# A change to a kernel

A Trainium2 kernel in raw Bass. Each change is traced through the code before it is run; then its result is given, and at the end why.

## The inputs

From the reference program:

~~~python
D_MODEL = 1024
BATCH = 1
SEQ = 256
DEPTH = 2
GRID_W = 64
CTX_LEN = 256
H_M = 4
DH_M = 128
M_W = H_M * DH_M
H_A = 8
H_KV = 2
DH_A = 64
A_Q = H_A * DH_A
A_KV = H_KV * DH_A
GQA_GROUP = H_A // H_KV
WINDOW = 128
WIN_BLOCK = 128
ROPE_THETA = 10000.0
AB_WIDTHS = (M_W, M_W, M_W, M_W, 4 * H_M, A_Q, A_KV, A_KV)
MIX_W = M_W + A_Q
H_C = 4
DK_C = 128
DV_C = 256
C_K = H_C * DK_C
C_V = H_C * DV_C
GATE_RANK = 16
GATE_TAU = 16.0
C_WIDTHS = (C_K, C_K, C_V, C_V, 2 * GATE_RANK)
CHUNK = 64
N_KEYS = 128
N_EXPERTS = N_KEYS * N_KEYS
PEER_HEADS = 8
PEER_TOPK = 16
PEER_KEY_DIM = 256
PEER_HALF = PEER_KEY_DIM // 2
PEER_CHUNK = 128
N_EVEN = (DEPTH + 1) // 2
N_ODD = DEPTH // 2
DEEPNORM_ALPHA = (2 * DEPTH) ** 0.25
DEEPNORM_BETA = (8 * DEPTH) ** -0.25
LN_EPS = 1e-5
DEPTH_2 = 1
EPS = 1e-6
CONV_WIDTH = 4
N_BRANCHES = 3
GMLP_WIDTH = D_MODEL
GMLP_GROUPS = 8
GMLP_GROUP_DIM = GMLP_WIDTH // GMLP_GROUPS
GMLP_CHUNK = 128
LRU_WIDTH = D_MODEL
LRU_HEADS = 8
LRU_C = 8.0
def setup_inputs(seed=0):
    out = dict(first_inputs(seed))
    for name, value in second_inputs(seed + 1).items():
        if name != "x":
            out[name + "_2"] = value
    return out
def setup_inputs(seed=0):
    import zlib
    import numpy as np
    out = dict(_drawn_inputs(seed))
    spreads = {}
    factors = {'b_mod': 4.77,
     'ab_norm_w': 8.0,
     'ab_sink': 8.0,
     'gla_gate_up': 3.091,
     'gla_norm_w': 8.0,
     'peer_wq': 5.851,
     'peer_keys': 5.783,
     'peer_u': 6.449,
     'peer_v': 5.739,
     'lru_b_r_2': 8.0,
     'lru_b_i_2': 7.497,
     'gmlp_ln_g_2': 2.722,
     'gmlp_ln_b_2': 3.053}
    for name, (base, spread) in spreads.items():
        noise = np.random.default_rng([zlib.crc32(name.encode()), seed]).standard_normal(out[name].shape)
        drawn = base * np.exp(spread * noise) if base else spread * noise
        out[name] = __import__('jax').numpy.asarray(drawn.astype(out[name].dtype))
    for name, factor in factors.items():
        out[name] = (out[name] * factor).astype(out[name].dtype)
    return out
~~~

## The kernel

This version passes the check below. Parts that the changes do not touch are left out, as marked.

~~~python
import math
from contextlib import ExitStack, contextmanager
import numpy as np
import concourse.bass as bass
from concourse import mybir
from concourse.alu_op_type import AluOpType as ALU
F32 = mybir.dt.float32
U32 = mybir.dt.uint32
ACT = mybir.ActivationFunctionType
AX_X = mybir.AxisListType.X
P = 128
D = 1024
KC = D // P
SEQ = 256
CTX = 256
TOK = CTX + SEQ
TT = TOK // P
BANK = 512
DEPTH = 2
# ... lines 20 to 26 left out
class Stage:
    def __init__(self, nc, name, ctx):
        self.nc, self.name, self.ctx, self.sems = nc, name, ctx, []
    def sem(self, name):
        s = self.ctx.enter_context(self.nc.semaphore(f"{self.name}_{name}"))
        self.sems.append(s)
        return s
    def sb(self, name, shape, dt=F32):
        return self.ctx.enter_context(self.nc.sbuf_tensor(f"{self.name}_{name}", shape, dt))
    def ps(self, name, shape, dt=F32):
        return self.ctx.enter_context(self.nc.psum_tensor(f"{self.name}_{name}", shape, dt))
@contextmanager
def stage(nc, name):
    with ExitStack() as ctx:
        st = Stage(nc, name, ctx)
        yield st
        for s in st.sems:
            nc.gpsimd.sem_clear(s)
        nc.all_engine_barrier()
class Link:
    def __init__(self, eng, sem, base=0):
        self.eng, self.sem, self.n = eng, sem, base
    def __call__(self, ins):
        self.n = self.n + 1
        ins.then_inc(self.sem, 1)
        self.eng.wait_ge(self.sem, self.n)
class Weights:
    def __init__(self, nc, ctx, plan):
        self.slots = ctx.enter_context(nc.sbuf_tensor("weight_slots", [P, 2, KC, BANK], F32))
        self.loaded = [ctx.enter_context(nc.semaphore(f"weights_loaded{s}")) for s in range(2)]
        self.plan = plan
        self.at = 0
        self.n = 0
    def tiles(self, entry):
        _, w, n_cols, kb = entry
        rows = w.rearrange("(b k p) n -> b p k n", p=P, k=KC)
        return [(rows[b], n0, min(BANK, n_cols - n0)) for n0 in range(0, n_cols, BANK) for b in range(kb)]
    def ahead(self, i):
        at = self.at
# ... lines 66 to 72 left out
    def load(self, sp, i, n0=None):
# ... lines 74 to 76 left out
        rows, first, width = tile
        slot = (self.n + i) % 2
        sp.dma_start(self.slots[:, slot, :, 0:width], rows[:, :, ds(first if n0 is None else n0, width)]).then_inc(self.loaded[slot], 16)
    def begin(self, sp):
        if self.plan[self.at] is None:
            self.at += 1
        for i in range(2):
            self.load(sp, i)
# ... lines 85 to 98 stand in the diff
    else:
        flat = out.rearrange("p m n -> p (m n)")
    per_bank = BANK // n_tok if feature else 1
    n_banks = 4 // per_bank if feature else len(tiles)
    def groups(width):
        if feature:
            return [(f, P, n_tok, f // per_bank, f % per_bank * n_tok) for f in range(width // P)]
        return [(m, size, width, m, 0) for m, (_, size) in enumerate(tiles)]
    def where(n0, g, size):
        if feature:
            return ds((n0 // P + g) * n_tok if isinstance(n0, int) else n0 * n_tok // P + g * n_tok, size)
        return ds(g * n_cols + n0, size)
    both = func is None and len(groups(BANK)) > 1 and side is None
    with stage(nc, name) as st:
        acc = st.ps("acc", [P, 2, n_banks, BANK])
        mm_done = st.sem("mm_done")
# ... lines 115 to 120 stand in the diff
                parts[at][engine](eng)
        def multiply(pe, i, width, turn, half, b, t):
            slot = (weights.n + i) % 2 if isinstance(i, int) else (weights.n + half) % 2
            pe.wait_ge(weights.loaded[slot], weights.count(i if isinstance(i, int) else half, turn))
            if b == 0:
                pe.wait_ge(act_out, t + 1)
                if both:
                    pe.wait_ge(dve_out, t + 1)
            todo = groups(width)
            for g, rows, cols, bank, col in todo:
                for k in range(KC):
# ... lines 132 to 136 left out
                    last = nc.tensor.matmul(acc[0:rows, half, bank, col:col + cols], lhs, rhs,
                                            start=(b == 0 and k == 0), stop=(b == kb - 1 and k == KC - 1))
                if g == todo[-1][0]:
                    last.then_inc(mm_done, 1)
                if side:
                    do("tensor", pe, (t * kb + b) * len(todo) + g)
        def empty(eng, mine, n_steps, n0, width, half, dve, tile):
            eng.wait_ge(mm_done, n_steps + 2)
# ... lines 145 to 151 stand in the diff
                    dst = flat[0:rows, where(n0, g, cols)]
                if dve:
                    ins = nc.vector.tensor_copy(dst, src)
                else:
                    ins = nc.scalar.activation(dst, src, func or ACT.Copy)
                if i == len(todo) - 1:
# ... lines 158 to 169 left out
        with nc.Block() as block:
            @block.sync
            def _(sp):
# ... lines 173 to 178 left out
                if looped:
                    with sp.Fori(0, looped) as i:
                        for s in range(2):
                            sp.wait_ge(mm_done, i * 2 + (s + 3))
                            weights.load(sp, s + 2, i * (2 * BANK) + (s + 2) * BANK)
                for i in range(2 * looped, steps):
                    sp.wait_ge(mm_done, i + 3)
# ... lines 186 to 190 left out
            def _(pe):
                pe.sem_inc(mm_done, 2)
                def one(t, n0, width, half, turn):
                    for b in range(kb):
                        i = t * kb + b
                        multiply(pe, i, width, i // 2 if isinstance(i, int) else turn, half, b, t)
                run(pe, one)
                for at in range(steps * len(groups(BANK)), len(parts)):
                    do("tensor", pe, at)
# ... lines 200 to 212 left out
            def _(dve):
                dve.sem_inc(dve_out, 2)
                if both:
                    run(dve, lambda t, n0, width, half, turn: empty(dve, dve_out, t * kb + kb, n0, width, half, True, t))
                for at in range(len(parts)):
                    do("vector", dve, at)
    weights.n += steps
    weights.at += 1
def stage_transpose(nc, name, ident, src, dst, tiles, chunks, mod=None, x=None, make=None):
    with stage(nc, name) as st:
        loaded = st.sem("loaded")
# ... lines 224 to 226 left out
        chain = st.sem("chain")
        ps = st.ps("turned", [P, 4, 4, P])
        rows = st.sb("rows", [P, 4, D]) if mod else None
        per = min(4, chunks)
        quads = [(m, q) for m in range(len(tiles)) for q in range(chunks // per)]
        with nc.Block() as block:
            if mod:
                @block.vector
                def _(dve):
                    link = Link(dve, chain)
                    dve.wait_ge(loaded, 32 * len(mod))
                    for i, (ms, _, _) in enumerate(mod):
                        for m in ms:
                            link(nc.vector.tensor_tensor(src[:, m, :], x[:, m, :], rows[:, 2 * i, :], ALU.mult))
                            nc.vector.tensor_tensor(src[:, m, :], src[:, m, :], rows[:, 2 * i + 1, :], ALU.add).then_inc(made, 1)
            if make:
                @block.vector
                def _(dve):
                    link = Link(dve, chain)
                    for i in range(len(tiles)):
                        make(link, i).then_inc(made, 1)
# ... lines 248 to 259 left out
            def _(act):
                for i, (_, scale, shift) in enumerate(mod or []):
                    act.dma_start(rows[:, 2 * i, :], scale.partition_broadcast(P)).then_inc(loaded, 16)
                    act.dma_start(rows[:, 2 * i + 1, :], shift.partition_broadcast(P)).then_inc(loaded, 16)
                for i, (m, q) in enumerate(quads):
                    act.wait_ge(turned, i + 1)
                    nc.scalar.activation(dst[:, per * q:per * q + per, m * P:(m + 1) * P], ps[:, i % 4, 0:per, :], ACT.Copy).then_inc(emptied, 1)
def turn_parts(nc, st, ident, src, dst, tiles, chunks, banks=2, ready=None, per_part=2):
    per = min(4, chunks)
    turned, emptied = st.sem("turn_done"), st.sem("turn_emptied")
    ps = st.ps("turn", [P, banks, 4, P])
# ... lines 271 to 283 left out
        def scalar(act):
            for i in range(lo, hi):
                m, q = quads[i]
                act.wait_ge(turned, i + 1)
                nc.scalar.activation(dst[:, per * q:per * q + per, m * P:(m + 1) * P], ps[:, i % banks, 0:per, :], ACT.Copy).then_inc(emptied, 1)
# ... lines 289 to 293 left out
        planned, _, n, _ = weights.plan[weights.at]
        assert planned == name, (planned, name)
        self.nc, self.weights, self.silu_c, self.banks = nc, weights, silu_c, banks
        self.tiles = n // BANK
        self.bias, self.mod_rows, self.first = bias, mod_rows, first
        self.bias_sb = st.sb("mod_bias", [2, 2, BANK])
        self.rows = st.sb("mod_rows", [2, 2, BANK])
        self.used, self.taken = st.sem("mod_used"), st.sem("mod_taken")
# ... lines 302 to 357 left out
        cols = st.sb("cols", [P, KC, 2])
        loaded = st.sem("loaded")
        with nc.Block() as block:
            @block.sync
            def _(sp):
                sp.dma_start(cols[:, :, 0], c.rearrange("a (k p) -> p (a k)", p=P), allow_slow_non_contiguous=True).then_inc(loaded, 16)
                sp.dma_start(cols[:, :, 1], c_ctx.rearrange("(k p) -> p k", p=P), allow_slow_non_contiguous=True).then_inc(loaded, 16)
                weights.begin(sp)
            @block.scalar
            def _(act):
                act.wait_ge(loaded, 32)
                nc.scalar.activation(silu_c[:, :, :], cols[:, :, :], ACT.Silu)
def stage_first_modulation(nc, weights, silu_c, bias, mod_rows, pairs):
    with stage(nc, "mod0") as st:
        loaded = st.sem("loaded")
        ps = st.ps("mod", [P, 2, BANK])
# ... lines 374 to 376 left out
            def _(sp):
                for dst, src in pairs:
                    sp.dma_start(dst, src).then_inc(loaded, 16)
                mod.sync(sp)
                sp.wait_ge(loaded, 16 * len(pairs))
            @block.tensor
            def _(pe):
                mod.tensor(pe, 0, 1)
            @block.vector
            def _(dve):
                mod.vector(dve, 0, 1)
    mod.done()
class NormRows:
    def __init__(self, sb, name, gates, ln, mods=()):
# ... lines 391 to 396 left out
        self.weight, self.bias = self.buffer[:, n, :], self.buffer[:, n + 1, :]
        self.mod = {m: (self.buffer[:, n + 2 + 2 * i, :], self.buffer[:, n + 3 + 2 * i, :]) for i, (ms, _, _) in enumerate(mods) for m in ms}
        self.there = False
    def load(self, eng, sem, mod_sem=None):
        for i, (dst, src) in enumerate(self.pairs):
            eng.dma_start(dst, src).then_inc(mod_sem if mod_sem is not None and i >= self.norm_rows else sem, 16)
def stage_residual_norm(nc, name, x, y, tiles, rows, weights=None, turn=None, keys=None, loads=()):
    with stage(nc, name) as st:
        loaded, chain, var_ready, std_ready = st.sem("loaded"), st.sem("chain"), st.sem("var_ready"), st.sem("std_ready")
# ... lines 406 to 410 left out
        ps = st.ps("turned", [P, 4, 4, P])
# ... lines 412 to 421 left out
        with nc.Block() as block:
            @block.sync
            def _(sp):
# ... lines 425 to 430 left out
                for dst, src, there in loads:
                    sp.dma_start(dst, src).then_inc(there, 16)
            @block.vector
            def _(dve):
# ... lines 435 to 437 left out
                def sums(i):
# ... lines 439 to 441 left out
                    nc.vector.bn_stats(stats[:, 0, :], x[:, m, 0:BANK]).then_inc(chain, 1)
# ... lines 443 to 445 left out
                    nc.vector.tensor_scalar(agg[:, i, 1:2], agg[:, i, 1:2], LN_EPS, None, ALU.add).then_inc(var_ready, 1)
                def normalise(i):
# ... lines 448 to 453 left out
                    if turn:
                        scale, shift = rows.mod[m]
# ... lines 456 to 458 left out
                        nc.vector.tensor_tensor(h[:, i, :], h[:, i, :], shift, ALU.add).then_inc(made, 1)
# ... lines 460 to 492 left out
H_M = 4
H_A, H_KV, DH_A = 8, 2, 64
GROUP = H_A // H_KV
M_W = H_M * P
A_Q = H_A * DH_A
A_KV = H_KV * DH_A
SEEN = [{0: [(1, 4)], 1: [(2, 4)], 2: [(3, 4)], 3: []},
        {0: [(2, 4)], 1: [(0, 1), (2, 4)], 2: [], 3: [(2, 3)]}]
def sources(d, t):
    return [s for s in range(TT) if s == t or any(a <= t < b for a, b in SEEN[d][s])]
# ... lines 503 to 590 stand in the diff
        e = st.sb("e", [P, TT, TOK])
        w = st.sb("w", [P, TT, TOK])
        den = st.sb("den", [P, TT])
        ps_s = st.ps("scores", [P, TT, BANK])
        ps_m = st.ps("m_bcast", [P, BANK])
        ps_o = st.ps("out", [P, 2, BANK])
        scored, m_sent, far_ready, e_ready, w_ready, out_done, out_taken, chain = (
            st.sem(x) for x in ("scored", "m_sent", "far_ready", "e_ready", "w_ready", "out_done", "out_taken", "chain"))
        units = [(h, d) for h in range(H_M) for d in range(2)]
# ... lines 600 to 603 left out
        with nc.Block() as block:
            @block.tensor
            def _(pe):
                for u, (h, d) in enumerate(units):
# ... lines 608 to 614 left out
                    nc.tensor.matmul(ps_m[:, :], sel[0:4, h, :], m_rows[:, d, :], start=True, stop=True).then_inc(m_sent, 1)
# ... lines 616 to 619 left out
                    for t in range(TT):
                        src = sources(d, t)
# ... lines 622 to 626 left out
            def _(act):
                for u, (h, d) in enumerate(units):
# ... lines 629 to 637 left out
                    last.then_inc(e_ready, 1)
            @block.sync
            def _(sp):
                mod.sync(sp)
            @block.vector
            def _(dve):
                link = Link(dve, chain)
                for u, (h, d) in enumerate(units):
                    dve.wait_ge(m_sent, u + 1)
                    if u:
                        dve.wait_ge(e_ready, u)
                    nc.vector.tensor_tensor(m_far[:, :], ps_m[:, :], far[:, d, :], ALU.add).then_inc(far_ready, 1)
                    dve.wait_ge(e_ready, u + 1)
# ... lines 651 to 653 left out
                    for s in range(TT):
                        for t0, t1 in [(s, s + 1)] + SEEN[d][s]:
                            sl = slice(t0 * P, t1 * P)
# ... lines 657 to 663 left out
                    link(nc.vector.tensor_tensor(den[:, :], den[:, :], g_cols[:, d, :, 1, h], ALU.max))
                    link(nc.vector.reciprocal(den[:, :], den[:, :]))
                    for t in range(TT):
                        o = hm[:, t, h * P:(h + 1) * P]
                        if d == 0:
                            link(nc.vector.tensor_scalar(o, out_ap(t, P), den[:, t:t + 1], None, ALU.mult))
                        else:
# ... lines 671 to 686 stand in the diff
    with stage(nc, "attn") as st:
        qr = st.sb("qr", [P, GROUP, H_KV, DH_A])
        kr = st.sb("kr", [P, H_KV, DH_A])
        t1, t2, t3, t4 = (st.sb(f"rot{i}", [P, heads, 32]) for i in range(4))
        qt = st.sb("qt", [P, GROUP, TOK])
        kt = st.sb("kt", [P, TOK])
# ... lines 693 to 703 left out
        loaded, rotated, turned, copied, scored, masked, max_ready, exped, p_turned, p_copied, out_done, out_taken, chain, achain = (
            st.sem(x) for x in names)
        units = [(m, kv, j) for m in range(TT) for kv in range(H_KV) for j in range(GROUP)]
# ... lines 707 to 711 left out
            def _(sp):
                sp.dma_start(sink_b[:, :], sink.partition_broadcast(P)).then_inc(loaded, 16)
                mod.sync(sp)
# ... lines 715 to 840 left out
        rows = st.sb("rows", [P, n])
# ... lines 842 to 844 left out
        loaded, chain, ss_ready, rs_ready, gated = (st.sem(x) for x in ("loaded", "chain", "ss_ready", "rs_ready", "gated"))
        with nc.Block() as block:
            @block.scalar
            def _(act):
                act.dma_start(rows[:, :], norm_w.partition_broadcast(P)).then_inc(loaded, 16)
                for i, m in enumerate(tiles):
                    act.wait_ge(ss_ready, i + 1)
                    nc.scalar.activation(rs[:, i, :], ss[:, i, :], ACT.Sqrt).then_inc(rs_ready, 1)
                for i, m in enumerate(tiles):
                    if gate is not None:
                        nc.scalar.activation(gate[:, m, :], gate[:, m, :], gate_func).then_inc(gated, 1)
# ... lines 856 to 876 left out
HEADS, TOPK, KEYS = 8, 16, 128
# ... lines 878 to 883 left out
    steps = n_groups * HEADS * group
# ... lines 885 to 890 left out
    units = [(0, lo, hi, half) for lo, hi in ((0, P), (P, n_tok)) for half in range(2)]
# ... lines 892 to 915 left out
        acc = st.ps("acc", [P, D])
# ... lines 917 to 935 left out
            def _(sp):
                for visit in range(2, visits):
                    sp.wait_ge(q_done, 2 * visit)
                    sp.dma_start(wq_slots[:, visit % 2, :, :], wq[visit % HEADS]).then_inc(wq_loaded[visit % 2], 16)
                for s in range(2):
                    sp.wait_ge(wq_loaded[s], wq_before + 16 * visits // 2)
# ... lines 942 to 1166 left out
H_C, DV_C, RANK = 4, 256, 16
# ... lines 1168 to 1172 left out
    units = [(h, d) for h in range(H_C) for d in range(2)]
# ... lines 1174 to 1178 left out
        bias = st.sb("bias", [P, 2, H_C])
# ... lines 1180 to 1190 left out
        ps_l = st.ps("logits", [P, 2, BANK])
# ... lines 1192 to 1203 left out
            def _(sp):
                sp.dma_start(wl[:, :, :], low_w.rearrange("(k p) n -> p k n", p=P)).then_inc(loaded, 16)
                sp.dma_start(up[:, :, :], gate_up.rearrange("d r n -> r d n")).then_inc(loaded, 16)
                for d in range(2):
                    sp.dma_start(bias[:, d, :], gate_b[d].rearrange("(h p) -> p h", p=P), allow_slow_non_contiguous=True).then_inc(loaded, 16)
                mod.sync(sp)
# ... lines 1210 to 1386 left out
LT = SEQ // P
GROUPS = 8
S_HEADS, S_DIM, S_GROUPS = 16, 64, 4
def norm_parts(st, x, off, w, b, eps):
    rows = st.sb("ln_rows", [P, 2, D])
# ... lines 1392 to 1394 left out
    loaded, chain, var_ready, std_ready, normed = (st.sem(f"ln_{n}") for n in ("loaded", "chain", "var_ready", "std_ready", "normed"))
    def sync(sp):
        sp.dma_start(rows[:, 0, :], w.partition_broadcast(P)).then_inc(loaded, 16)
        sp.dma_start(rows[:, 1, :], b.partition_broadcast(P)).then_inc(loaded, 16)
    def vector(dve):
        link = Link(dve, chain)
# ... lines 1401 to 1413 left out
    def scalar(act):
        for i in range(LT):
            act.wait_ge(var_ready, i + 1)
            st.nc.scalar.activation(std[:, i:i + 1], agg[:, i, 1:2], ACT.Sqrt).then_inc(std_ready, 1)
# ... lines 1418 to 1422 left out
    loaded, turned, masked, mixed, read, chain = (st.sem(f"mix_{n}") for n in ("loaded", "turned", "masked", "mixed", "read", "chain"))
    ps = st.ps("mix", [P, GROUPS, P])
    norm, normed = norm_parts(st, uv, D, ln_w, ln_b, EPS2)
    def sync(sp):
        sp.dma_start(w[:, 0, :].rearrange("t (g s) -> t g s", s=P), w_s.rearrange("g t s -> t g s")).then_inc(loaded, 16)
        sp.dma_start(b[:, :], b_s.rearrange("g t -> t g"), allow_slow_non_contiguous=True).then_inc(loaded, 16)
# ... lines 1429 to 1445 left out
        def vector(dve):
            dve.wait_ge(mixed, c + 1)
            o = ya[:, c, :].rearrange("p (g e) -> p g e", e=P)
            nc.vector.tensor_tensor(o, ps[:, :, :], b[:, :].unsqueeze(2).to_broadcast([P, GROUPS, P]), ALU.add).then_inc(read, 1)
            dve.wait_ge(read, c + 1)
            nc.vector.tensor_tensor(ya[:, c, :], ya[:, c, :], uv[:, c, 0:D], ALU.mult).then_inc(chain, 1)
        return {"tensor": tensor, "vector": vector}
    turns, _, _ = turn_parts(nc, st, ident, ya, ya_t, range(LT), KC, ready=lambda pe: pe.wait_ge(chain, LT))
# ... lines 1454 to 1458 left out
    loaded, chain, silu_done = (st.sem(f"{tag}_{n}") for n in ("loaded", "chain", "silu_done"))
    def sync(sp):
        for k in range(taps):
            sp.dma_start(wc[:, k, :], w[k].rearrange("(c p) -> p c", p=P), allow_slow_non_contiguous=True).then_inc(loaded, 16)
        sp.dma_start(bc[:, :], b.rearrange("(c p) -> p c", p=P), allow_slow_non_contiguous=True).then_inc(loaded, 16)
# ... lines 1464 to 1475 left out
    def scalar(act):
        act.wait_ge(chain, taps)
        nc.scalar.activation(out[:, :, :], out[:, :, :], ACT.Silu).then_inc(silu_done, 1)
# ... lines 1479 to 1483 left out
    cols = st.sb("cols", [P, 6, GROUPS])
# ... lines 1485 to 1488 left out
    ps = st.ps("gates", [P, 2, 2, SEQ])
    names = "loaded gated emptied ln_ready loga_ready tanh_ready a_ready root_in root_out chain achain".split()
    loaded, gated, emptied, ln_ready, loga_ready, tanh_ready, a_ready, root_in, root_out, chain, achain = (st.sem(n) for n in names)
    def sync(sp):
        sp.dma_start(wr[:, :, :], w_r.rearrange("h i j -> i h j")).then_inc(loaded, 16)
        sp.dma_start(wi[:, :, :], w_i.rearrange("h i j -> i h j")).then_inc(loaded, 16)
        for n, src in enumerate((b_r, b_i, lam)):
            sp.dma_start(cols[:, n, :], src.rearrange("(c p) -> p c", p=P), allow_slow_non_contiguous=True).then_inc(loaded, 16)
    def decay(act):
        link = Link(act, achain)
# ... lines 1499 to 1511 left out
        def scalar(act):
            for h in (h0, h0 + 1):
                act.wait_ge(gated, h + 1)
                nc.scalar.activation(r[:, h, :], ps[:, h % 2, 0, :], ACT.Sigmoid, bias=cols[:, 0, h:h + 1])
                nc.scalar.activation(i_t[:, h, :], ps[:, h % 2, 1, :], ACT.Sigmoid, bias=cols[:, 1, h:h + 1]).then_inc(emptied, 1)
        return {"tensor": tensor, "scalar": scalar}
    def powers(act):
        act.wait_ge(loga_ready, 1)
        nc.scalar.activation(th[:, :, :], r[:, :, :], ACT.Tanh).then_inc(tanh_ready, 1)
        act.wait_ge(tanh_ready, 1)
        nc.scalar.activation(r[:, :, :], r[:, :, :], ACT.Exp).then_inc(a_ready, 1)
# ... lines 1523 to 1526 left out
        link = Link(dve, chain)
# ... lines 1528 to 1566 left out
     mult_done, y_taken, chain, achain) = (st.sem(f"ssd_{n}") for n in names)
    dve_link = Link(nc.vector, chain)
    def sync(sp):
        sp.dma_start(wd[:, :, :], w_dt.rearrange("(k p) n -> p k n", p=P)).then_inc(loaded, 16)
        sp.dma_start(par[:, 0:1], dt_bias.rearrange("(h o) -> h o", o=1)).then_inc(loaded, 16)
        sp.dma_start(par[:, 1:2], a_log.rearrange("(h o) -> h o", o=1)).then_inc(loaded, 16)
        sp.dma_start(dsk[:, :], d_skip.partition_broadcast(P)).then_inc(loaded, 16)
# ... lines 1574 to 1579 left out
        link = Link(act, achain)
# ... lines 1581 to 1589 left out
        link = dve_link
# ... lines 1591 to 1604 left out
        link = dve_link
        dve.wait_ge(cols_done, 1)
        pc = ps_d[:, 256:256 + 4 * S_HEADS].rearrange("p (c n h) -> p c n h", n=2, h=S_HEADS)
# ... lines 1608 to 1664 left out
        before = [h for h in (2 * j - 2, 2 * j - 1) if h >= 0]
# ... lines 1666 to 1672 left out
        def scalar(act):
            if j == 0:
                act.wait_ge(xdt_ready, 1)
            for h in hs:
                head_scalar(act, h)
# ... lines 1678 to 1690 left out
def gate_parts(nc, st, g, b_gate, branches, out):
    rows = st.sb("gate_rows", [P, 3, D])
    loaded, biased, gated, chain = (st.sem(f"gate_{n}") for n in ("loaded", "biased", "gated", "chain"))
    link = Link(nc.vector, chain)
    order = [(c, i) for i in range(3) for c in range(LT)]
    def logits(c, i):
        return g[:, c, i * D:(i + 1) * D]
    def sync(sp):
        for i in range(3):
            sp.dma_start(rows[:, i, :], b_gate[i].partition_broadcast(P)).then_inc(loaded, 16)
    def bias(dve):
# ... lines 1702 to 1717 left out
def stage_rms(nc, name, x, g, out, ident, added=None, out_t=None, stored=None, loads=()):
    with stage(nc, name) as st:
# ... lines 1720 to 1722 left out
        loaded, chain, ss_ready, rs_ready, made, turned, emptied, out_stored = (
            st.sem(n) for n in ("loaded", "chain", "ss_ready", "rs_ready", "made", "turned", "emptied", "out_stored"))
        ps = st.ps("turned", [P, 4, 4, P])
        quads = [(m, q) for m in range(LT) for q in range(KC // 4)] if out_t is not None else []
        with nc.Block() as block:
            if loads or stored is not None:
                @block.sync
                def _(sp):
                    for dst, src in loads:
                        sp.dma_start(dst, src).then_inc(loaded, 16)
                    if stored is not None:
                        for m in range(LT):
                            sp.wait_ge(made, m + 1)
                            sp.dma_start(stored[:, m, :], out[:, m, :]).then_inc(out_stored, 16)
                        sp.wait_ge(out_stored, 16 * LT)
            @block.vector
            def _(dve):
                link = Link(dve, chain)
                for m in range(LT):
# ... lines 1742 to 1744 left out
                    nc.vector.tensor_scalar(ss[:, m:m + 1], ss[:, m:m + 1], 1.0 / D, EPS2, ALU.mult, ALU.add).then_inc(ss_ready, 1)
# ... lines 1746 to 1753 left out
                def _(pe):
                    for i, (m, q) in enumerate(quads):
                        pe.wait_ge(made, m + 1)
                        for k in range(4):
                            c = 4 * q + k
                            last = nc.tensor.transpose(ps[:, i, k, :], out[:, m, c * P:(c + 1) * P], ident)
                        last.then_inc(turned, 1)
            @block.scalar
            def _(act):
                for m in range(LT):
                    act.wait_ge(ss_ready, m + 1)
                    nc.scalar.activation(rs[:, m:m + 1], ss[:, m:m + 1], ACT.Sqrt).then_inc(rs_ready, 1)
                for i, (m, q) in enumerate(quads):
                    act.wait_ge(turned, i + 1)
                    nc.scalar.activation(out_t[:, 4 * q:4 * q + 4, m * P:(m + 1) * P], ps[:, i, :, :], ACT.Copy)
def stage_ops(nc, name, make):
    with stage(nc, name) as st:
        chain = st.sem("chain")
        with nc.Block() as block:
            @block.vector
            def _(dve):
                make(Link(dve, chain))
def weight_plan(a):
    plan = []
    def some(w, *parts):
        for name, at, n in parts:
            plan.append((name, w[:, at:at + n], n, 1))
    some(a["w_mod"][0], ("mod0_first", 0, 2 * D))
    qkv = 4 * M_W + 16
# ... lines 1783 to 1804 left out
def buffers(nc, ctx):
    return lambda name, shape, dt=F32: ctx.enter_context(nc.sbuf_tensor(name, shape, dt))
# ... lines 1807 to 1810 left out
def mixer_ab(nc, weights, consts, a, cat, h_t, y, mod0, mod1):
    w = a["ab_w_in"][0]
    tiles = token_tiles(TT)
    with ExitStack() as ctx:
        sb = buffers(nc, ctx)
        o = sb("ab_o", [P, TT, M_W])
        hm = sb("ab_hm", [P, TT, M_W])
        with ExitStack() as ctx2:
            sb = buffers(nc, ctx2)
            qk_t = y[:, :, :].rearrange("p m (a t) -> p (m a) t", t=TOK)
            v_aug = sb("ab_v_aug", [P, TT, H_M, P + 2])
# ... lines 1822 to 1835 stand in the diff
        stage_transpose(nc, "ab_turn", consts["ident"][:, :], cat, h_t, range(TT), KC)
def mixer_c(nc, weights, consts, a, h, h_t, y, mod1):
    w = a["gla_w_in"][0]
    ck, cv = H_C * P, H_C * DV_C
    scratch = [t[:, :, :].rearrange("p m (a t) -> p (m a) t", t=TOK) for t in (h, y)]
    with ExitStack() as ctx:
        sb = buffers(nc, ctx)
# ... lines 1843 to 1858 left out
def second_block(nc, weights, consts, a, x, hn, out):
    ident = consts["ident"][:, :]
    tiles = token_tiles(LT)
    w = a["w_in_2"][0]
    dt = 7 * D
    with ExitStack() as ctx:
        sb = buffers(nc, ctx)
        h_t = sb("b_h_t", [P, KC, SEQ])
# ... lines 1867 to 1869 left out
        with ExitStack() as ctx2:
            branches = [buffers(nc, ctx2)(f"b_branch{i}", [P, LT, D]) for i in range(3)]
            with ExitStack() as c:
                sb = buffers(nc, c)
                uv = sb("b_uv", [P, LT, 2 * D])
                with ExitStack() as c2:
# ... lines 1876 to 1878 left out
                    stage_linear(nc, "b_lg", weights, h_t, tiles, gate, feature=True, func=ACT.Gelu_apprx_tanh,
                                 side=lambda st: conv_parts(nc, st, "conv", xr, KC, a["lru_conv_w_2"][0], a["lru_conv_b_2"][0], xc, False)[0])
                    stage_linear(nc, "b_za", weights, h_t, tiles, uv, func=ACT.Gelu_apprx_tanh,
                                 side=lambda st: lru_parts(nc, st, xc, gate, a["lru_w_r_2"][0], a["lru_b_r_2"][0], a["lru_w_i_2"][0],
                                                           a["lru_b_i_2"][0], a["lru_lambda_2"][0], lambda pe: None))
                    stage_linear(nc, "b_wb", weights, gate, tiles, branches[1])
                with ExitStack() as c2:
# ... lines 1886 to 1889 left out
                    with ExitStack() as c3:
                        xr = buffers(nc, c3)("b_sxr", [P, 2 * KC, SEQ])
                        stage_linear(nc, "b_xbc", weights, h_t, tiles, xr, feature=True,
                                     side=lambda st: gmlp_parts(nc, st, uv, a["gmlp_ln_g_2"][0], a["gmlp_ln_b_2"][0], a["gmlp_w_s_2"][0],
                                                                a["gmlp_b_s_2"][0], ident, consts["sees"][:, 0, :], ya, ya_t))
                        stage_linear(nc, "b_z", weights, h_t, tiles, zs, func=ACT.Silu,
                                     side=lambda st: conv_parts(nc, st, "conv", xr, 2 * KC, a["ssd_conv_w_2"][0], a["ssd_conv_b_2"][0], xc, True)[0])
                    g = sb("b_g", [P, LT, 3 * D])
                    stage_linear(nc, "b_g", weights, h_t, tiles, g,
                                 side=lambda st: ssd_parts(nc, st, h_t, w[:, dt:dt + S_HEADS], a["ssd_dt_bias_2"][0], a["ssd_a_log_2"][0],
# ... lines 1900 to 1902 left out
                    stage_linear(nc, "b_wa", weights, ya_t, tiles, branches[0],
                                 side=lambda st: turn_parts(nc, st, ident, y, y_t, range(LT), KC)[0])
                    stage_linear(nc, "b_wc", weights, y_t, tiles, branches[2],
                                 side=lambda st: gate_parts(nc, st, g, a["b_gate_2"][0], branches, hn))
# ... lines 1907 to 1921 left out
def shape_constants():
# ... lines 1923 to 1932 left out
    sel = np.zeros((16, 16, P), np.float32)
# ... lines 1934 to 1944 left out
def build(nc, a, const_d, out):
# ... lines 1946 to 1953 left out
    with ExitStack() as ctx:
        sb = buffers(nc, ctx)
        consts = {k: sb(f"const_{k}", list(v.shape)) for k, v in const_d.items()}
        x = sb("x_tiles", [P, TT, D])
        weights = Weights(nc, ctx, weight_plan(a))
# ... lines 1959 to 1965 left out
        ident = consts["ident"][:, :]
# ... lines 1967 to 1969 left out
            h_t = sb("h_t", [P, KC, TOK])
# ... lines 1971 to 2012 left out
def kernel(**inputs):
# ... lines 2014 to 2020 left out
    wq = arrays["in_peer_wq"].reshape(DEPTH, KC, P, HEADS, 2 * P).transpose(0, 3, 2, 1, 4)
    arrays["query_weights"] = np.ascontiguousarray(wq)
    a["query_weights"] = nc.dram_tensor("query_weights", arrays["query_weights"].shape, F32, kind="ExternalInput").ap()
    for name, value in shape_constants().items():
        arrays[f"constant_{name}"] = value
        const_d[name] = nc.dram_tensor(f"constant_{name}", value.shape, F32, kind="ExternalInput").ap()
# ... lines 2027 to 2030 left out
~~~

## The check

Each version is built for the chip and then run in the instruction-level simulator with its race detector on. The run must end, and the outputs must be finite and agree with the reference within bounds. A version can fail by a data race, a semaphore race, a deadlock, NaN or inf, wrong values, a read of memory that it has not written, or a refusal by the build. The simulator fills memory that was never written with NaN and refuses most reads of bytes that still belong to an earlier tile.

## Change 1, to the kernel above

~~~diff
--- before.py
+++ after.py
@@ -85,14 +85,16 @@
     def count(self, i, turn):
         before = (self.n + 1 - (self.n + i) % 2) // 2
         return 16 * before + 16 * turn + 16
-def stage_linear(nc, name, weights, act_t, tiles, out, feature=False, func=None, side=None, rows=None):
+def stage_linear(nc, name, weights, act_t, tiles, out, feature=False, func=None, side=None, rows=None, by_head=None):
     planned, w, n_cols, kb = weights.plan[weights.at]
     assert planned == name, (planned, name)
     n_tok = tiles[-1][0] + tiles[-1][1]
     full, tail = divmod(n_cols, BANK)
     steps = len(weights.tiles(weights.plan[weights.at]))
-    by_tile = len(out.shape) == 4
-    if by_tile:
+    by_tile = len(out.shape) == 4 and by_head is None
+    if by_head:
+        flat = out
+    elif by_tile:
         flat = out
     elif feature:
         flat = out.rearrange("p f t -> p (f t)")
@@ -115,6 +117,7 @@
         act_out = st.sem("act_out")
         dve_out = st.sem("dve_out")
         rows_loaded = st.sem("rows_loaded")
+        st.acc = acc
         parts = side(st) if side else []
         def do(engine, eng, at):
             if at < len(parts) and engine in parts[at]:
@@ -145,7 +148,10 @@
             todo = [x for x in groups(width) if not both or x[3] % 2 == (1 if dve else 0)]
             for i, (g, rows, cols, bank, col) in enumerate(todo):
                 src = acc[0:rows, half, bank, col:col + cols]
-                if by_tile:
+                if by_head:
+                    heads = cols // by_head
+                    dst, src = flat[0:rows, g, n0 // by_head:n0 // by_head + heads, 0:by_head], src.rearrange("p (h e) -> p h e", e=by_head)
+                elif by_tile:
                     f = ds(tile * (BANK // P) + g, 1)
                     dst, src = flat[:, :, f, :].rearrange("p m o t -> p m (o t)"), src.rearrange("p (m t) -> p m t", t=P)
                 else:
@@ -503,88 +509,90 @@
 def reversed_time(ap2, seg):
     a = ap2[:, seg * SEQ:(seg + 1) * SEQ]
     return a[:, ::-1]
-def stage_gates(nc, act_t, w, gate_b, ident, sel, g_cols, m_rows):
-    with stage(nc, "gates") as st:
-        wg = st.sb("w", [P, KC, 16])
-        wq = st.sb("w_quadrants", [P, KC, 4, 32])
-        bias = st.sb("bias", [4, 4])
-        g = st.sb("g", [4, 4, TOK])
-        tmp = st.sb("tmp", [4, 2, TOK])
-        scan = st.sb("scan", [4, 2, 3, TOK])
-        zero_one = st.sb("zero_one", [4, 2, TOK])
-        mm = st.sb("mm", [4, 2, 2, TOK])
-        rows = st.sb("rows", [4, 2, 2, TOK])
-        ps = st.ps("ps", [P, BANK])
-        pc = st.ps("pc", [P, 2, TT, 2, 4])
-        loaded, mm_done, g_ready = st.sem("loaded"), st.sem("mm_done"), st.sem("g_ready")
-        ln_ready, chain, m_ready, e_ready, rows_ready, cols_done = (
-            st.sem(x) for x in ("ln_ready", "chain", "m_ready", "e_ready", "rows_ready", "cols_done"))
-        achain, spread = st.sem("achain"), st.sem("spread")
-        with nc.Block() as block:
-            @block.tensor
-            def _(pe):
-                pe.wait_ge(spread, 1)
-                for k in range(KC):
-                    last = nc.tensor.matmul(ps[:, :], wq[:, k, :, :].rearrange("p j c -> p (j c)"), act_t[:, k, 0:TOK],
-                                            start=(k == 0), stop=(k == KC - 1))
-                last.then_inc(mm_done, 1)
-                pe.wait_ge(rows_ready, 1)
-                for d in range(2):
-                    for m in range(TT):
-                        for y in range(2):
-                            last = nc.tensor.matmul(pc[:, d, m, y, :], rows[:, d, y, m * P:(m + 1) * P], ident[0:4, 0:4],
-                                                    start=True, stop=True)
-                last.then_inc(cols_done, 1)
-            @block.scalar
-            def _(act):
-                link = Link(act, achain)
-                act.dma_start(wg[:, :, :], w.rearrange("(k p) n -> p k n", p=P)).then_inc(loaded, 16)
-                act.dma_start(bias[:, :], gate_b.rearrange("d y h -> h (d y)"), allow_slow_non_contiguous=True).then_inc(loaded, 16)
-                act.wait_ge(mm_done, 1)
-                for j in range(4):
-                    link(nc.scalar.activation(g[:, j, :], ps[32 * j:32 * j + 4, :], ACT.Identity, bias=bias[:, j:j + 1]))
-                for d in range(2):
-                    link(nc.scalar.activation(tmp[:, d, :], g[:, 2 * d + 1, :], ACT.Abs))
-                    link(nc.scalar.activation(tmp[:, d, :], tmp[:, d, :], ACT.Exp, scale=-1.0))
-                    nc.scalar.activation(tmp[:, d, :], tmp[:, d, :], ACT.Ln, bias=1.0).then_inc(ln_ready, 1)
-                for d in range(2):
-                    act.wait_ge(m_ready, d + 1)
-                    nc.scalar.activation(mm[:, d, 1, :], mm[:, d, 1, :], ACT.Exp, scale=-1.0).then_inc(e_ready, 1)
-            @block.vector
-            def _(dve):
-                link = Link(dve, chain)
-                link(nc.vector.memset(wq[:, :, :, :].rearrange("p k j c -> p (k j c)"), 0.0))
-                dve.wait_ge(loaded, 32)
-                nc.vector.tensor_copy(wq[:, :, :, 0:4], wg[:, :, :].rearrange("p k (j c) -> p k j c", c=4)).then_inc(spread, 1)
-                link(nc.vector.memset(zero_one[:, 0, :], 0.0))
-                link(nc.vector.memset(zero_one[:, 1, :], 1.0))
-                for d in range(2):
-                    dve.wait_ge(ln_ready, d + 1)
-                    for seg in range(2):
-                        sl = slice(seg * SEQ, (seg + 1) * SEQ)
-                        src = (lambda ap: ap[:, sl]) if d == 0 else (lambda ap: reversed_time(ap, seg))
-                        last = nc.vector.scalar_tensor_tensor(scan[:, d, 0, sl], src(g[:, 2 * d + 1, :]), 0.0, src(tmp[:, d, :]), ALU.min, ALU.subtract)
-                    link(last)
-                    link(nc.vector.tensor_tensor_scan(scan[:, d, 1, :], zero_one[:, 1, :], scan[:, d, 0, :], 0.0, ALU.mult, ALU.add))
-                    for seg in range(2):
-                        sl = slice(seg * SEQ, (seg + 1) * SEQ)
-                        src = (lambda ap: ap[:, sl]) if d == 0 else (lambda ap: reversed_time(ap, seg))
-                        last = nc.vector.tensor_tensor(scan[:, d, 2, sl], src(g[:, 2 * d, :]), scan[:, d, 1, sl], ALU.subtract)
-                    link(last)
-                    link(nc.vector.tensor_tensor_scan(mm[:, d, 0, :], zero_one[:, 0, :], scan[:, d, 2, :], 0.0, ALU.add, ALU.max))
-                    nc.vector.tensor_tensor(mm[:, d, 1, :], mm[:, d, 0, :], scan[:, d, 1, :], ALU.add).then_inc(m_ready, 1)
-                for d in range(2):
-                    dve.wait_ge(e_ready, d + 1)
-                    for seg in range(2):
-                        sl = slice(seg * SEQ, (seg + 1) * SEQ)
-                        src = (lambda ap: ap[:, sl]) if d == 0 else (lambda ap: reversed_time(ap, seg))
-                        nc.vector.tensor_copy(rows[:, d, 0, sl], src(scan[:, d, 2, :]))
-                        nc.vector.tensor_copy(rows[:, d, 1, sl], src(mm[:, d, 1, :]))
-                        last = nc.vector.tensor_copy(m_rows[:, d, sl], src(mm[:, d, 0, :]))
-                last.then_inc(rows_ready, 1)
-                dve.wait_ge(cols_done, 1)
-                nc.vector.tensor_copy(g_cols[:, :, :, :, :].rearrange("p d m y h -> p (d m y h)"),
-                                      pc[:, :, :, :, :].rearrange("p d m y h -> p (d m y h)"))
+def gate_column_parts(nc, st, act_t, w, gate_b, ident, v_aug, g_cols, m_rows):
+    wg = st.sb("g_w", [P, KC, 16])
+    wq = st.sb("g_w_quadrants", [P, KC, 4, 32])
+    bias = st.sb("g_bias", [4, 4])
+    g = st.sb("g_logits", [4, 4, TOK])
+    tmp = st.sb("g_tmp", [4, 2, TOK])
+    scan = st.sb("g_scan", [4, 2, 3, TOK])
+    zero_one = st.sb("g_zero_one", [4, 2, TOK])
+    mm = st.sb("g_mm", [4, 2, 2, TOK])
+    rows = st.sb("g_rows", [P, TOK])
+    loaded, mm_done, ln_ready, chain, m_ready, e_ready, rows_ready, cols_done, achain, spread = (
+        st.sem(f"g_{x}") for x in "loaded mm_done ln_ready chain m_ready e_ready rows_ready cols_done achain spread".split())
+    ps = st.acc[:, 1, 0:2, BANK // 2:BANK]
+    pc = st.acc[:, 1, 2, BANK // 2:BANK // 2 + TT * 16].rearrange("p (m d y h) -> p m d y h", d=2, y=2, h=4)
+    units = ident[:, :].rearrange("p (i c) -> p i c", c=32)[:, :, 0:4]
+    def sync(sp):
+        sp.dma_start(wg[:, :, :], w.rearrange("(k p) n -> p k n", p=P)).then_inc(loaded, 16)
+        sp.dma_start(bias[:, :], gate_b.rearrange("d y h -> h (d y)"), allow_slow_non_contiguous=True).then_inc(loaded, 16)
+    def logits(pe):
+        pe.wait_ge(spread, 1)
+        for seg in range(2):
+            for k in range(KC):
+                last = nc.tensor.matmul(ps[:, seg, :], wq[:, k, :, :].rearrange("p j c -> p (j c)"), act_t[:, k, seg * SEQ:(seg + 1) * SEQ],
+                                        start=(k == 0), stop=(k == KC - 1))
+        last.then_inc(mm_done, 1)
+    def columns(pe):
+        pe.wait_ge(rows_ready, 1)
+        for m in range(TT):
+            last = nc.tensor.matmul(pc[:, m, :, :, :].rearrange("p d y h -> p (d y) h"), rows[:, m * P:(m + 1) * P], units, start=True, stop=True)
+        last.then_inc(cols_done, 1)
+    def scalar(act):
+        link = Link(act, achain)
+        act.wait_ge(mm_done, 1)
+        for j in range(4):
+            link(nc.scalar.activation(g[:, j, :].rearrange("p (s t) -> p s t", t=SEQ), ps[32 * j:32 * j + 4, :, :], ACT.Identity, bias=bias[:, j:j + 1]))
+        for d in range(2):
+            link(nc.scalar.activation(tmp[:, d, :], g[:, 2 * d + 1, :], ACT.Abs))
+        for d in range(2):
+            link(nc.scalar.activation(tmp[:, d, :], tmp[:, d, :], ACT.Exp, scale=-1.0))
+        for d in range(2):
+            nc.scalar.activation(tmp[:, d, :], tmp[:, d, :], ACT.Ln, bias=1.0).then_inc(ln_ready, 1)
+    def powers(act):
+        for d in range(2):
+            act.wait_ge(m_ready, d + 1)
+            nc.scalar.activation(mm[:, d, 1, :], mm[:, d, 1, :], ACT.Exp, scale=-1.0).then_inc(e_ready, 1)
+    def vector(dve):
+        link = Link(dve, chain)
+        link(nc.vector.memset(wq[:, :, :, :].rearrange("p k j c -> p (k j c)"), 0.0))
+        dve.wait_ge(loaded, 32)
+        nc.vector.tensor_copy(wq[:, :, :, 0:4], wg[:, :, :].rearrange("p k (j c) -> p k j c", c=4)).then_inc(spread, 1)
+        link(nc.vector.memset(zero_one[:, 0, :], 0.0))
+        link(nc.vector.memset(zero_one[:, 1, :], 1.0))
+        link(nc.vector.memset(rows[:, :], 0.0))
+        link(nc.vector.memset(v_aug[:, :, :, P:P + 1].rearrange("p m h o -> p (m h) o"), 1.0))
+        for d in range(2):
+            dve.wait_ge(ln_ready, d + 1)
+            for seg in range(2):
+                sl = slice(seg * SEQ, (seg + 1) * SEQ)
+                src = (lambda ap: ap[:, sl]) if d == 0 else (lambda ap: reversed_time(ap, seg))
+                last = nc.vector.scalar_tensor_tensor(scan[:, d, 0, sl], src(g[:, 2 * d + 1, :]), 0.0, src(tmp[:, d, :]), ALU.min, ALU.subtract)
+            link(last)
+            link(nc.vector.tensor_tensor_scan(scan[:, d, 1, :], zero_one[:, 1, :], scan[:, d, 0, :], 0.0, ALU.mult, ALU.add))
+            for seg in range(2):
+                sl = slice(seg * SEQ, (seg + 1) * SEQ)
+                src = (lambda ap: ap[:, sl]) if d == 0 else (lambda ap: reversed_time(ap, seg))
+                last = nc.vector.tensor_tensor(scan[:, d, 2, sl], src(g[:, 2 * d, :]), scan[:, d, 1, sl], ALU.subtract)
+            link(last)
+            link(nc.vector.tensor_tensor_scan(mm[:, d, 0, :], zero_one[:, 0, :], scan[:, d, 2, :], 0.0, ALU.add, ALU.max))
+            nc.vector.tensor_tensor(mm[:, d, 1, :], mm[:, d, 0, :], scan[:, d, 1, :], ALU.add).then_inc(m_ready, 1)
+        for d in range(2):
+            dve.wait_ge(e_ready, d + 1)
+            for seg in range(2):
+                sl = slice(seg * SEQ, (seg + 1) * SEQ)
+                src = (lambda ap: ap[:, sl]) if d == 0 else (lambda ap: reversed_time(ap, seg))
+                at = [32 * (2 * d + y) for y in range(2)]
+                nc.vector.tensor_copy(rows[at[0]:at[0] + 4, sl], src(scan[:, d, 2, :]))
+                nc.vector.tensor_copy(m_rows[:, d, sl], src(mm[:, d, 0, :]))
+                last = nc.vector.tensor_copy(rows[at[1]:at[1] + 4, sl], src(mm[:, d, 1, :]))
+        last.then_inc(rows_ready, 1)
+    def taken(dve):
+        dve.wait_ge(cols_done, 1)
+        nc.vector.tensor_copy(g_cols[:, :, :, :, :].rearrange("p d m y h -> p m d y h"), pc)
+    return [{"sync": sync, "tensor": logits, "scalar": scalar, "vector": vector}, {}, {}, {}, {"scalar": powers}, {}, {}, {},
+            {"tensor": columns, "vector": taken}]
 def stage_mlstm(nc, qk_t, v_aug, g_cols, m_rows, sel, far, hm, weights, mod_args):
     with stage(nc, "mlstm") as st:
         m_far = st.sb("m_far", [P, TOK])
@@ -671,16 +679,6 @@
                             link(nc.vector.scalar_tensor_tensor(o, out_ap(t, P), den[:, t:t + 1], o, ALU.mult, ALU.add))
                     dve.sem_inc(out_taken, 1)
     mod.done()
-def stage_value_ones(nc, name, v, v_aug):
-    with stage(nc, name) as st:
-        chain = st.sem("chain")
-        with nc.Block() as block:
-            @block.vector
-            def _(dve):
-                link = Link(dve, chain)
-                link(nc.vector.memset(v_aug[:, :, :, P:P + 1].rearrange("p m h o -> p (m h) o"), 1.0))
-                for m in range(TT):
-                    link(nc.vector.tensor_copy(v_aug[:, m, :, 0:P], v[:, m, :].rearrange("p (h e) -> p h e", e=P)))
 def stage_attention(nc, qkv, cos, sin, bars, sink, ident, cat, weights, mod_args):
     heads = H_A + H_KV
     scale = DH_A ** -0.5
@@ -1822,14 +1820,11 @@
             g_cols = sb("ab_g_cols", [P, 2, TT, 2, H_M])
             m_rows = sb("ab_m_rows", [H_M, 2, TOK])
             qkv = sb("ab_qkv", [P, TT, A_Q + 2 * A_KV])
-            with ExitStack() as ctx3:
-                v = buffers(nc, ctx3)("ab_v", [P, TT, M_W])
-                stage_linear(nc, "ab_v", weights, h_t, tiles, v)
-                stage_value_ones(nc, "ab_ones", v, v_aug)
+            stage_linear(nc, "ab_v", weights, h_t, tiles, v_aug, by_head=P)
             stage_linear(nc, "ab_qk", weights, h_t, tiles, qk_t, feature=True)
             stage_linear(nc, "ab_o", weights, h_t, tiles, o)
-            stage_gates(nc, h_t, w[:, 4 * M_W:4 * M_W + 16], a["ab_gate_b"][0], consts["ident"], consts["sel"], g_cols, m_rows)
-            stage_linear(nc, "ab_qkv", weights, h_t, tiles, qkv)
+            stage_linear(nc, "ab_qkv", weights, h_t, tiles, qkv,
+                         side=lambda st: gate_column_parts(nc, st, h_t, w[:, 4 * M_W:4 * M_W + 16], a["ab_gate_b"][0], consts["ident"], v_aug, g_cols, m_rows))
             stage_mlstm(nc, qk_t, v_aug, g_cols, m_rows, consts["sel"], consts["far"], hm, weights, mod0)
             stage_attention(nc, qkv, consts["cos"], consts["sin"], consts["bars"], a["ab_sink"][0], consts["ident"][:, :], cat, weights, mod1)
         stage_head_norm(nc, "ab_norm", hm, range(TT), H_M, P, a["ab_norm_w"][0], o, ACT.Sigmoid, cat, LN_EPS)
~~~

### Trace

1. Hunks in order.
 - `stage_linear` gains `by_head`; `by_tile` and `flat` are chosen anew.
 - `st.acc = acc` is set before `side(st)`.
 - `empty` gets a `by_head` destination in `v_aug`.
 - `stage_gates` becomes `gate_column_parts`. It uses ten `g_` semaphores and SBUF buffers, and its PSUM lies inside `acc` half 1: banks 0 and 1 columns 256:512, bank 2 columns 256:320.
 - `rows` becomes [P, TOK], and `columns` uses four matmuls instead of sixteen.
 - `stage_value_ones` goes.
 - In `mixer_ab`, `v` and its two stages become one call, and the gates become the `side` of "ab_qkv".

2. The `by_head` path for ab_v: n_cols 512, one step, n0 = 0, `by_head` = 128, so `heads` = 4. The destination is `v_aug[0:128, g, 0:4, 0:128]`. The source, 512 columns as (4, 128), has the same shape. `side is None` and `func is None` make `both` true, so ACT takes even banks and DVE odd ones. Does a 4-D `out` fall into the by_tile branch? `and by_head is None` prevents that. Columns 0:128 of all heads are written for g = 0..3.

3. Who writes the ones column, `v_aug[..., P:P+1]`? The memset in `vector` does, under `link`. Its reader is `stage_mlstm`, after the all-engine barrier of "ab_qkv". ab_v writes only 0:P and ended earlier, so no bytes overlap.

4. Space: PSUM for ab_qkv is `acc` [P, 2, 4, 512] fp32, all 8 banks; the side adds none. In SBUF the side holds about 43.5 KiB, against more in the old gates stage, whose `rows` alone took 8 KiB. `v` is gone as well. There is no growth.

5. Shapes in the gate maths. `ps` is [P, 2, 256]. Each `logits` matmul has 128 stationary columns and 256 moving ones, inside one bank. ACT reads `ps[32*j:32*j+4, :, :]` into g viewed as (2, 256), which agrees. `units` is ident viewed as [128, 4, 32] cut to [128, 4, 4]. The product gives out[t, i, c] = rows[32i+c, t], and i = 2d+y matches `32 * (2 * d + y)`. The other partitions of `rows` hold 0.0 from a linked memset, so no NaN enters the contraction. Writes start at partitions 0, 32, 64, 96.

6. `taken` copies `pc` (p m d y h) into `g_cols` in the same order of dimensions, [P, 4, 2, 2, 4] on both sides, with four free dimensions before merging. VectorE may read PSUM with one tensor input. The Trainium skill describes 4-D operands; nothing printed refuses this.

7. Accumulation bits. The width-256 step 1 writes half 1, columns 0:256 of banks 0..3. `logits` is part 0 and is issued on PE after step 0, group 0. Its k = 0..7 groups close for both segments before step 1 starts anything there. Step 1's `start` clears bank bits but not data, as the Trainium skill's PSUM page states. Sums stay right. `columns` is part 8, run by `range(steps * len(groups(BANK)), len(parts))` = range(8, 9), after every step matmul. No open group is cut.

8. Deadlock: `logits` waits `spread`, which waits `loaded` ≥ 32 from two DMAs. ACT's `scalar` waits g_mm_done. DVE waits ln_ready 1 and 2, then e_ready. ACT's `powers` waits m_ready 1 and 2, which DVE gives before it waits e_ready. PE's `columns` comes last. No cycle shows, though the ACT loop (lines 200 to 212) and the tail of `empty` are left out.

9. Now bank ordering. Is ACT's read of `ps` ordered with PE's step 1 matmuls? Those go to half 1, first bank 0 then bank 1, the same two banks `ps` covers, and after them banks 2 and 3. Before step 1 PE waits for `weights.loaded`, and for `act_out` ≥ t + 1 = 2. `dve_out` is primed by `dve.sem_inc(dve_out, 2)`. Priming for `act_out` lies in left-out lines, but step 0's wait for 1 comes before anything could be emptied, so some priming is necessary. With the same amount, 2, the step 1 wait is met at once. None of the g_ semaphores is waited on by PE between `logits` and step 1. The next PE wait on them is `rows_ready` in `columns`.

10. Run it. PE issues group 0 of step 0, then sixteen logits matmuls with g_mm_done = 1, groups 1, 2 and 3 of step 0, then step 1 group 0 into bank 0 columns 0:256 at partitions 0..127. ACT's four Identity activations each wait for the preceding one through `link`. They read partitions 0:4, 32:36, 64:68 and 96:100 of banks 0 and 1. If ACT takes them after its first copy of step 0, which waits for all of step 0 (`eng.wait_ge(mm_done, n_steps + 2)`), they fall directly on PE's writes to banks 0 and 1. If ACT takes them earlier, they may finish in time, but nothing orders that either. The bytes are disjoint (0:256 against 256:512), while bank and quadrant are shared.

11. Disjoint bytes do not help on the chip. The PSUM page says a TensorE write and a ScalarE read in one bank and quadrant collide even at disjoint columns, and it asks for guarding by bank × quadrant. Whether the detector flags an unordered pair with different bytes is not printed. The passing code's split `x[3] % 2` by bank, not by group, shows banks kept to one engine.

12. The second place is `columns`, which writes half 1 bank 2 at 256:320 after `rows_ready`. ACT's emptying of step 1 group 2 reads bank 2 columns 0:256. `rows_ready` depends on `powers`, part 4. If ACT runs part 4 amid its step 1 copies, the group 2 copy follows it with no wait by PE. DVE's `taken` against that same ACT copy is another such pair, though many DVE copies lie between.

13. Remaining places. `last.then_inc(rows_ready, 1)` sits on the last copy of an in-order engine, later than every `rows` write. `tmp` goes Abs, Exp, Ln with links between. `m_rows` is read only after the barrier. The weight plan order v, qk, o, qkv is unchanged.

14. Weighing: values, bits, space and cycles hold on the printed lines. The open fault is PE writing banks 0 and 1 of half 1 while ACT reads `ps` there, with the bank 2 pair after it. The forecast is a PSUM bank conflict, tempered by the chance that only overlapping bytes are checked.

Verdict before the run: it fails with a data race (chance of passing: 42 in 100).

### Result

The version failed with a data race.

~~~text
PsumBankConflict: PSUM bank conflict (core 0): PE WRITE(ab_qkv_acc) and the earlier Activation READ(ab_qkv_acc) both use PSUM bank 4, partitions 0-31, and nothing orders them: the earlier instruction is Activation instruction #22 and engine PE is only synchronized with Activation instructions through #21.
Prior Instruction I-732 : ACT Activation wait:S[ab_qkv_g_mm_done]>=1 out=[dt.float32@ab_qkv_g_logits_set:[[2048, 4], [1, 512]]] in=[dt.float32@ab_qkv_acc_set+2304:[[4096, 4], [512, 2], [1, 256]], dt.float32@ab_qkv_g_bias_set:[[4, 4], [1, 1]], 1, 0] func=ActivationFunctionType.Identity  update:S[ab_qkv_g_achain]++1
Current Instruction I-691 :  PE Matmult wait:S[ab_qkv_act_out]>=2 out=[dt.float32@ab_qkv_acc_set+2048:[[4096, 128], [1, 256]]] in=[dt.float32@weight_slots_set+4096:[[8192, 128], [1, 256]], dt.float32@h_t_set:[[4096, 128], [1, 128]]] start_tensor_calc=True stop_tensor_calc=False tile_size=(128, 128) tile_position=(0, 0) 
~~~

## Trying a fix

Steps 9 and 10 found it: I-732, Activation #22, reads `ps` in bank 4, while I-691, step 1's PE matmul, knows ACT only through #21, its `ab_qkv_act_out` wait of 2 notwithstanding. Step 12's bank 2 pair in `columns` needs ordering too.

~~~diff
--- before.py
+++ after.py
@@ -118,5 +118,5 @@
         dve_out = st.sem("dve_out")
         rows_loaded = st.sem("rows_loaded")
-        st.acc = acc
+        st.acc, st.act_out = acc, act_out
         parts = side(st) if side else []
         def do(engine, eng, at):
@@ -535,5 +535,8 @@
                                         start=(k == 0), stop=(k == KC - 1))
         last.then_inc(mm_done, 1)
+    def logits_read(pe):
+        pe.wait_ge(achain, 4)
     def columns(pe):
+        pe.wait_ge(st.act_out, 4)
         pe.wait_ge(rows_ready, 1)
         for m in range(TT):
@@ -592,5 +595,5 @@
         dve.wait_ge(cols_done, 1)
         nc.vector.tensor_copy(g_cols[:, :, :, :, :].rearrange("p d m y h -> p m d y h"), pc)
-    return [{"sync": sync, "tensor": logits, "scalar": scalar, "vector": vector}, {}, {}, {}, {"scalar": powers}, {}, {}, {},
+    return [{"sync": sync, "tensor": logits, "scalar": scalar, "vector": vector}, {}, {}, {"tensor": logits_read}, {"scalar": powers}, {}, {}, {},
             {"tensor": columns, "vector": taken}]
 def stage_mlstm(nc, qk_t, v_aug, g_cols, m_rows, sel, far, hm, weights, mod_args):
~~~

Part 3 holds PE until four linked Identity reads end; it follows step 0's `mm_done`, so ACT can empty step 0 first if it must. `columns` waits for `act_out` 4: likely 2 primed, plus one for each of two steps. ACT's emptying needs nothing from `columns`, so no cycle shows. The risks are the left-out ACT loop and that priming; values and space stay as they were. Chance of passing: 88 in 100.

The patched version passed the check.

The pass shows that both added waits are met, and it shows no further fault; the patched version was not run on a chip. The patch cures the fault. Step 1's matmuls give up overlap with the four Identity reads, and `columns` with step 1's emptying, the copy of bank 3 included. The count of 4 for `act_out` rests on left-out priming and increments. No run tested the `columns` wait alone, so its need is not proven. No other place to mend shows.

## Why change 1 failed

The deciding rule is bank × quadrant exclusion: a TensorE write and a ScalarE read that share both need an order, whatever their columns. It comes from the Trainium skill's PSUM page, and the checker enforces it. Before the change, `stage_gates` had its own stage and PSUM tensors, behind a barrier.

A chip would be exposed too: the page measures such pairs colliding even at disjoint columns, with wrong data read. The actual overlap in time here is not run.

The trace in hindsight. The forecast was right, by the right cause. Steps 9 and 10 decided it. One number is false. Step 4: "about 43.5 KiB"; the nine buffers sum to 43,536 bytes, about 42.5 KiB, without effect on the verdict.

Step 11's doubt is settled: the checker flags disjoint bytes in a shared bank. The `act_out` priming of 2 in step 9 rested on left-out lines and inference. Step 8 and the order of copies in steps 10 and 12 also lean on left-out code. Step 12's second pair, in bank 2 of half 1, was reported by no run. The patched version orders it by the `act_out` wait in `columns`, if the left-out priming and increments are as inferred, so whether it would have been flagged stays open.

To carry over. When side work borrows unused columns of a double-buffered PSUM accumulator, check by bank × quadrant that any two accesses by different engines there are ordered, such as the side's reads and the main loop's next matmul. A wait orders the side's reads only if the increments it needs come after those reads; the `act_out` wait of 2 reached only Activation instruction #21, before the first Identity read.
